# A change to a kernel

A Trainium2 kernel in Tile for eight cores. Each change is traced through the code before it is run; then its result is given, and at the end why.

## The inputs

From the reference program:

~~~python
D_MODEL = 2048
BATCH = 1
SEQ = 256
DEPTH = 2
PLE_DIM = 256
D_FF = 4 * D_MODEL
N_EVEN = (DEPTH + 1) // 2
N_ODD = DEPTH // 2
NORM_EPS = 1e-6
POOL_WINDOWS = (2, 4, 8, 16)
POOL_GROUP = D_MODEL // 16
POOL_WIDTH = POOL_GROUP * len(POOL_WINDOWS)
GLA_HEADS = 4
GLA_WIDTH = D_MODEL - POOL_WIDTH
GLA_DV = GLA_WIDTH // GLA_HEADS
GLA_DK = GLA_DV // 2
GLA_QK = GLA_HEADS * GLA_DK
GLA_GATE_RANK = 16
GLA_TAU = 16.0
GLA_CHUNK = 64
EVEN_SPLITS = (POOL_WIDTH, POOL_WIDTH + GLA_QK, POOL_WIDTH + 2 * GLA_QK,
               POOL_WIDTH + 2 * GLA_QK + GLA_WIDTH, POOL_WIDTH + 2 * GLA_QK + 2 * GLA_WIDTH)
EVEN_IN = POOL_WIDTH + 2 * GLA_QK + 2 * GLA_WIDTH + GLA_GATE_RANK
EVEN_MIX = POOL_WIDTH + GLA_WIDTH
RWKV_HEAD = 64
RWKV_WIDTH = D_MODEL // 2
RWKV_HEADS = RWKV_WIDTH // RWKV_HEAD
RWKV_DECAY_RANK = 64
RWKV_A_RANK = 64
RWKV_GATE_RANK = 160
RWKV_IN = 3 * RWKV_WIDTH + RWKV_DECAY_RANK + RWKV_A_RANK + RWKV_GATE_RANK
RWKV_LN_EPS = 64e-5
DIL_HEAD = 128
~~~

The reference program's inputs, by name, type and shape, before any split over the cores:

~~~text
x: bfloat16 [1, 256, 2048]
p: bfloat16 [2, 1, 256, 256]
norm_mix_pre: bfloat16 [2, 2048]
norm_mix_post: bfloat16 [2, 2048]
norm_ffn_pre: bfloat16 [2, 2048]
norm_ffn_post: bfloat16 [2, 2048]
ev_w_in: bfloat16 [1, 2048, 5136]
ev_w_out: bfloat16 [1, 2048, 2048]
pool_w: bfloat16 [1, 4, 128, 128]
pool_scale: bfloat16 [1, 512]
gla_gate_w2: bfloat16 [1, 16, 768]
gla_gate_b: bfloat16 [1, 768]
gla_norm: bfloat16 [1, 384]
od_w_in: bfloat16 [1, 2048, 6432]
od_w_out: bfloat16 [1, 2048, 2048]
rwkv_mu: bfloat16 [1, 3360]
rwkv_w0: bfloat16 [1, 1024]
rwkv_w2: bfloat16 [1, 64, 1024]
rwkv_a0: bfloat16 [1, 1024]
rwkv_a2: bfloat16 [1, 64, 1024]
rwkv_g2: bfloat16 [1, 160, 1024]
rwkv_k_k: bfloat16 [1, 1024]
rwkv_k_a: bfloat16 [1, 1024]
rwkv_r_k: bfloat16 [1, 16, 64]
rwkv_ln_w: bfloat16 [1, 1024]
rwkv_ln_b: bfloat16 [1, 1024]
ffn_up: bfloat16 [2, 2048, 8192]
ffn_down: bfloat16 [2, 8192, 2048]
ple_proj: bfloat16 [2, 256, 2048]
ple_gate: bfloat16 [2, 2048, 2048]
ple_norm: bfloat16 [2, 2048]
~~~

## The kernel

This version passes the check below. Parts that the changes do not touch are left out, as marked.

~~~python
import contextlib
import numpy as np
from concourse import mybir, bass
A8 = ("core_a", "core_b", "hbm")
BF = mybir.dt.bfloat16
F32 = mybir.dt.float32
ALU = mybir.AluOpType
ACT = mybir.ActivationFunctionType
AX = mybir.AxisListType
GROUPS = [list(range(8))]
D = 2048
EPS = 1e-6
def input_shard_spec():
    return {
        "norm_mix_post": (None, A8),
        "norm_ffn_pre": (None, A8),
        "norm_ffn_post": (None, A8),
        "ple_norm": (None, A8),
        "ev_w_out": (None, None, A8),
        "od_w_out": (None, None, A8),
        "ffn_up": (None, None, A8),
        "ffn_down": (None, A8, None),
# ... lines 23 to 69 left out
    mult = (
        ((qi - kj) <= 128).astype(np.float64)
        + ((qi - kj) % 4 == 0)
        + ((qi - kj) % 16 == 0)
    ) * (kj <= qi)
# ... lines 75 to 78 left out
def kernel(tc, ins, outs):
# ... lines 80 to 94 left out
    ):
        cnt = [0]
        phase = [None]
        GLOBAL = set("xT R Rx Rb st allst tot rs_v XG0 XG1 xg0 xg1 sq ysb ptmp nv pv e4 gg projh xgp ygg pa pb0 pb1 pc pb_in".split())
        phases = contextlib.ExitStack()
        def enter(name):
            phases.close()
            phase[0] = phases.enter_context(tc.sbuf_pool(name=name, bufs=1))
        enter("mixer0")
        scopes = contextlib.ExitStack()
        def T(shape, dt=BF, tag=None, bufs=1, pool=None):
            cnt[0] += 1
            pool = pool or (sb if tag in GLOBAL else phase[0])
            return pool.tile(shape, dt, name=f"t{cnt[0]}_{tag or 'x'}", tag=tag or f"t{cnt[0]}", bufs=bufs)
        def ACC():
            cnt[0] += 1
            return pacc.tile([128, 512], F32, name=f"acc{cnt[0]}", tag="acc")
        def PS(dt=F32):
            cnt[0] += 1
            return pst.tile([128, 512 if dt == F32 else 1024], dt, name=f"ps{cnt[0]}", tag="ps")
        def mm(o, l, r, start=True, stop=True):
            return nc.tensor.matmul(o, l, r, start=start, stop=stop, skip_group_check=True)
        fill_bank = pfill.tile([128, 512], F32, name="fill_bank", tag="fill")
        def fill(n):
            for _ in range(n):
                mm(fill_bank[:], ones[:], ones[:, 0:1].to_broadcast([128, 512]))
        xga = [sb.tile([128, 8, 256], BF, name=f"xga{j}", tag=f"xga{j}") for j in range(2)]
        xgb = [sb.tile([128, 8, 256], BF, name=f"xgb{j}", tag=f"xgb{j}") for j in range(2)]
        ul = sb.tile([128, 8, 256], BF, name="ul", tag="ul")
        NST = 10
        stbuf = [sb.tile([128, 8, 2], F32, name=f"stb{i}", tag=f"stb{i}") for i in range(NST)]
        NSEM = NST + 2 * 14 + 2
# ... lines 127 to 129 left out
        def landing():
            turn[0] ^= 1
            return xga if turn[0] else xgb
        def bcast(dst, src, pattern, kind="repeat"):
            recv = cc.sems[nsem[0]]
            nsem[0] += 1
            inc = cc.remote_dma_broadcast_einops(dst, src, remote_sem=recv, **{kind: pattern})
            cc.wait_inc(recv, inc, acquire=[dst])
        flight = []
        gate_on = [None, 0]
        def gate_loads(inst, depth=3):
            gate_on[0], gate_on[1] = inst.ins.name, depth
        pv = nc.vector.partition_id()
        def load(dst, src, depth=3):
# ... lines 144 to 150 left out
            for name in after:
                tc.add_manual_dep(
# ... lines 153 to 158 left out
        def small(dst, src):
            nc.sync.dma_start(out=dst, in_=src)
        mats = cp.tile([128, 7 * 128], BF, name="mats")
# ... lines 162 to 170 left out
        identf = cp.tile([128, 128], F32, name="identf")
        xown = T([128, 2, 256], tag="xown")
        ones = cp.tile([128, 128], BF, name="ones")
        nc.vector.memset(ones[:], 1.0)
        cmat = cp.tile([128, 128], BF, name="cmat")
        onesf = cp.tile([128, 256], F32, name="onesf")
        nc.vector.memset(onesf[:], 1.0)
        neghalf = cp.tile([128, 4], F32, name="neghalf")
# ... lines 179 to 186 left out
        def wtile(name, width, tag=None):
            return wp.tile([128, 16, width], BF, name=name, tag=tag or name)
        def two(v):
            return v.rearrange("(t p) -> t p", p=128)
        def one(v):
            return v.rearrange("(t p) -> t p", t=1)
# ... lines 193 to 220 left out
        def prow(names, src, width=128):
            r = nrow[0]
            for i, nm in enumerate(names):
                rows[nm] = r + i
            small(pb_in[r : r + len(names), 0:width], src)
            nrow[0] += len(names)
# ... lines 227 to 231 left out
        wo_p = wp.tile([128, 4, 256], BF, name="wo_p", tag="wo_p")
        load(wo_p[:], ins["ev_w_out"][0][0:512].rearrange("(t p) f -> p t f", p=128))
        wo_g = wp.tile([96, 16, 256], BF, name="wo_g", tag="wo")
        load(wo_g[:], ins["ev_w_out"][0][512:2048].rearrange("(t p) f -> p t f", p=96))
        ups, downs = {}, {}
        def load_ups(l, which=range(4)):
            us = ins["ffn_up"][l].rearrange("(r j p) f -> p j r f", j=2, p=128)
            ups.setdefault(l, [])
            for j in range(2):
                for h in range(2):
                    if j * 2 + h not in which:
                        continue
                    t = wp.tile([128, 4, 1024], BF, name=f"up{l}{j}{h}", tag="ffn", bufs=7)
                    for q in range(2):
                        load(t[:, 2 * q : 2 * q + 2, :], us[:, j, h * 4 + 2 * q : h * 4 + 2 * q + 2, :])
                    ups[l].append(t)
        def load_downs(l, qs):
            ds_ = ins["ffn_down"][l].rearrange("(t p) f -> p t f", p=128)
            for q in qs:
                t = wp.tile([128, 2, 2048], BF, name=f"dn{l}{q}", tag="ffn", bufs=7)
                for e in range(2):
                    load(t[:, e, :], ds_[:, q * 2 + e, :])
                downs.setdefault(l, []).append(t)
        def load_ple(l):
            pj = wp.tile([128, 2, 256], BF, name=f"pj{l}", tag="pj", bufs=1)
            load(pj[:], ins["ple_proj"][l].rearrange("(t p) f -> p t f", p=128))
            pn = wp.tile([128, 2, 256], BF, name=f"pn{l}", tag="pn", bufs=1)
            load(pn[:], ins["p"][l][0].rearrange("(t p) f -> p t f", p=128))
            g = wp.tile([128, 16, 256], BF, name=f"pg{l}", tag="pg", bufs=1)
            for q in range(2):
                load(g[:, 8 * q : 8 * q + 8, :], ins["ple_gate"][l].rearrange("(t p) f -> p t f", p=128)[:, 8 * q : 8 * q + 8, :])
            return g, pj, pn
# ... lines 264 to 296 left out
        def nat_stats(parts, ncol=2):
            ps = PS()
            for t in range(2):
                for i, s in enumerate(parts):
                    P = s.shape[0]
                    mm(ps[:, t : t + 1], s[:, t * 128 : (t + 1) * 128], ones[0:P, 0:1], i == 0, i == len(parts) - 1)
            return ps
        last_st = [None]
        def gather_stats(parts):
            ps = nat_stats(parts)
            st = T([128, 2], F32, tag="st", bufs=2)
            last_st[0] = nc.vector.tensor_copy(st[:], ps[:, 0:2])
            allst = stbuf[nst[0]]
            nst[0] += 1
            bcast(allst[:], st[:], "R p f -> S p R f")
            return allst
        def total(allst):
            tot = T([128, 2], F32, tag="tot", bufs=2)
            nc.vector.tensor_reduce(tot[:], allst[:].rearrange("p r t -> p t r"), AX.X, ALU.add)
            return tot
        def rsqrt(dst, src, mul, eps, n=2):
            v = T([128, 4], F32, tag="rs_v", bufs=2)
            nc.vector.tensor_scalar(v[:, 0:n], src, mul, eps, ALU.mult, ALU.add)
            nc.gpsimd.tensor_tensor(dst, v[:, 0:n], neghalf[:, 0:n], ALU.pow)
        def row_bcast(r, P=128):
            ps = PS()
            for t in range(2):
                mm(ps[0:P, t * 128 : (t + 1) * 128], r[:, t : t + 1].to_broadcast([128, P]), identf[:])
            return ps
# ... lines 326 to 334 left out
        R = T([128, 2], F32, tag="R", bufs=2)
        rsqrt(R[:], ss0[:], 1.0 / D, EPS)
        XG = landing()
# ... lines 338 to 353 left out
        def own_x():
            tp = PS(BF)
            for j in range(2):
                for t in range(2):
                    nc.tensor.transpose(
                        tp[:, j * 256 + t * 128 : j * 256 + (t + 1) * 128], xown[:, t, j * 128 : (j + 1) * 128], ident
                    )
            xT = T([128, 2, 256], F32, tag="xT", bufs=2)
            nc.vector.tensor_copy(xT[:].rearrange("p j t -> p (j t)"), tp[:, 0:512])
            return xT
# ... lines 364 to 368 left out
        def load_params(l):
            n = 18 if l == 0 else nrow[0]
            pps = PS(BF)
            nc.tensor.transpose(pps[:, 0:n], pb_in[0:n, :], ident[0:n, 0:n])
            pbs[l] = T([128, 64], F32, tag=f"pb{l}")
            nc.vector.tensor_copy(pbs[l][:, 0:n], pps[:, 0:n])
        def P(name, i=0, n=128):
            if name in crows:
                return pc[0:n, crows[name] + i : crows[name] + i + 1]
            r = rows[name] + i
            return (pbs[1] or pbs[0])[0:n, r : r + 1]
        def P2(name):
            r = rows[name]
            return (pbs[1] or pbs[0])[:, r : r + 2]
        fill(4)
        rps = row_bcast(R)
        Rb = T([128, 256], F32, tag="Rb", bufs=2)
        nc.vector.tensor_copy(Rb[:], rps[:, 0:256])
        ORDER = [(j, r) for j in range(2) for r in range(8)]
        def projT(ps, w, c0, m, XG):
            for i, (j, r) in enumerate(ORDER):
                mm(ps, w[:, 2 * r + j, c0 : c0 + m], XG[j][:, r, :], i == 0, i == 15)
        def projN(ps, w, c0, n, XG, t):
            for i, (j, r) in enumerate(ORDER):
                mm(ps, XG[j][:, r, t * 128 : (t + 1) * 128], w[:, 2 * r + j, c0 : c0 + n], i == 0, i == 15)
        def norm_of(allst):
            v = T([128, 2], F32, tag="nv", bufs=2)
            nc.vector.tensor_scalar(v[:], total(allst)[:], 1.0 / D, EPS, ALU.mult, ALU.add)
            return v
        def prescale(xT, gnext):
            xgp = T([128, 2, 256], F32, tag="xgp")
            for j in range(2):
                nc.gpsimd.tensor_scalar(xgp[:, j, :], xT[:, j, :], P(gnext, j), None, ALU.mult)
            return xgp
        def send_xg(make):
            XG = landing()
            for j in range(2):
                xg = T([128, 256], tag=f"xg{j}", bufs=2)
                make(j, xg[:])
                bcast(XG[j][:], xg[:], "R p f -> S p R f")
            return XG
        def x_stats(xn_):
            sq = T([128, 2, 256], tag="sq", bufs=2)
            for j in range(2):
                nc.scalar.activation(sq[:, j, :], xn_[:, j, :], ACT.Square)
            return lambda: gather_stats([sq[:, 0, :], sq[:, 1, :]])
        def post_pre(yps, gpost, gnext, xT, e4=None):
            with tc.manual_schedule(engines={mybir.EngineType.Activation, mybir.EngineType.DVE}):
                return post_pre_(yps, gpost, gnext, xT, e4)
        def post_pre_(yps, gpost, gnext, xT, e4):
# ... lines 419 to 437 left out
            R = T([128, 2], F32, tag="R", bufs=2)
# ... lines 439 to 442 left out
            def make(j, dst):
                tmp = T([128, 256], F32, tag="ptmp", bufs=2)
                nc.vector.tensor_tensor(tmp[:], rb[:, 0:256], ygg[:, j, :], ALU.mult)
                nc.vector.tensor_tensor(dst, tmp[:], xgp[:, j, :], ALU.add)
            XG = send_xg(make)
# ... lines 448 to 453 left out
        def ffn_ple(l, xT, XG, xst, last):
            enter(f"ffn{l}")
            accs = [ACC() for _ in range(4)]
            H = T([128, 8, 256], tag="H")
# ... lines 458 to 486 left out
            for j in range(2):
                snd = T([128, 8, 256], tag="snd", bufs=2)
                for dp in range(4):
                    if j == 1 and dp == 3:
                        red = mm(fill_bank[:, 0:256], ident, recvs[0][:, 0, :])
                        XA = landing()
                        for jj in range(2):
                            xa = T([128, 256], tag=f"xg{jj}", bufs=2)
                            i_ = nc.vector.tensor_scalar(xa[:], xT[:, jj, :], P(f"ple_norm{l}", jj), None, ALU.mult)
                            tc.add_manual_dep(
# ... lines 497 to 567 left out
            def gate_mm(ps, X, j, m):
                for r in range(8):
                    mm(
                        ps[:, m * 256 : (m + 1) * 256],
                        pg[:, 2 * r + j, m * 128 : (m + 1) * 128],
                        X[j][:, r, :],
                        j == 0 and r == 0 and m == 0,
                        j == 1 and r == 7,
                    )
# ... lines 577 to 581 left out
            R = T([128, 2], F32, tag="R", bufs=2)
            nc.gpsimd.tensor_tensor(R[:], v[:], neghalf[:, 0:2], ALU.pow)
            YG = landing()
# ... lines 585 to 617 left out
            def gate(m):
                z = T([128, 256], F32, tag="zz", bufs=2)
                nc.vector.tensor_tensor(z[:], gpb[:, m * 256 : (m + 1) * 256], rr[:], ALU.mult)
                nc.vector.tensor_tensor(z[:], z[:], ta[:, m, :], ALU.add)
                nc.scalar.activation(th[:, m, :], z[:], ACT.Tanh, scale=0.5)
            def update(m):
                gp = T([128, 256], F32, tag="gp", bufs=2)
                nc.vector.scalar_tensor_tensor(gp[:], th[:, m, :], 1.0, projh[:, m, :], ALU.add, ALU.mult)
                nc.vector.tensor_tensor(xn_[:, m, :], gp[:], xT[:, m, :], ALU.add)
# ... lines 627 to 636 left out
            with tc.manual_schedule(engines={mybir.EngineType.Activation, mybir.EngineType.DVE}):
                XG = landing()
# ... lines 639 to 652 left out
        def load_rest0():
            load_downs(0, range(4))
            ple[0] = load_ple(0)
            W1["kq"] = wtile("o_kq", 256, "w_k")
            W1["rv"] = wtile("o_rv", 256, "w_q")
            W1["lr"] = wload(wtile("o_lr", 36, "w_u"), pid * 36 + 3072, 36)
            W1["k"] = wload(W1["kq"], pid * 128 + 1024, 128)
            W1["r"] = wload(W1["rv"], pid * 128, 128)
            W1["v"] = wload(wtile("o_v", 128, "w_v"), pid * 128 + 2048, 128)
        def load_rest1():
            W1["kd"] = wload(wtile("o_kd", 128, "w_g"), pid * 128 + 3360 + 1024, 128)
            odd = T([128, 1024], F32, tag="oddc", pool=wp)
            load(odd[:], c_odd[:, :])
            W1["odd"] = odd
            W1["qd"] = wload(W1["kq"], pid * 128 + 3360, 128, 128)
            W1["vd"] = wload(W1["rv"], pid * 128 + 3360 + 2048, 128, 128)
        def wload(t, off, width, c0=0):
            ow = ins["od_w_in"][0].rearrange("(t p) f -> p t f", p=128)
            for h in range(2):
                load(t[:, h * 8 : h * 8 + 8, c0 : c0 + width], ow[:, h * 8 : h * 8 + 8, bass.ds(off, width)])
            return t, c0
# ... lines 674 to 700 left out
        UN = ul[:, :, 0:128]
# ... lines 702 to 713 left out
        nc.vector.tensor_tensor(Dd[:], Bc[:], Bc[:, :, 63:64].to_broadcast([96, 4, 128]), ALU.subtract)
        nc.vector.tensor_scalar(Dd[:], Dd[:], 1280.0, -1280.0, ALU.min, ALU.max)
        Eq = T([96, 2, 256], F32, tag="Eq")
        Ek = T([96, 2, 256], F32, tag="Ek")
        dflat = Dd[:].rearrange("p (d t) i -> p d (t i)", d=2)
        ff = T([96, 2], F32, tag="ff")
        nc.scalar.activation(ff[:], fx[:], ACT.Exp, scale=1.0 / 16)
        nc.scalar.activation(Ek[:], dflat, ACT.Exp, scale=-1.0 / 16)
        nc.scalar.activation(Eq[:], dflat, ACT.Exp, scale=1.0 / 16)
        Rb2 = Rb[0:96, :].unsqueeze(1).to_broadcast([96, 2, 256])
        kps = ACC()
        for d in range(2):
# ... lines 726 to 738 left out
        for d in range(2):
            nc.vector.tensor_scalar(q1[:, d, :], qh[:, d, 128:256], ff[:, d : d + 1], None, ALU.mult)
        vps = ACC()
        for t in range(2):
            projN(vps[:, t * 256 : t * 256 + 192], w_v, 0, 192, XG, t)
        vn = T([128, 2, 192], tag="vn")
        for t in range(2):
            nc.scalar.activation(vn[:, t, :], vps[:, t * 256 : t * 256 + 192], ACT.Copy, scale=R[:, t : t + 1])
        PM = T([128, 4, 256], tag="PM")
        pls = []
        for half in range(2):
# ... lines 750 to 757 left out
            pl = T([128, 512], tag="pl", bufs=2)
            nc.scalar.copy(pl[:], ps[:])
            pls.append(pl)
        aps = PS()
# ... lines 762 to 771 left out
        nc.vector.tensor_tensor(at0[:, 0:128], aps[:, 0:128], causal, ALU.mult)
        nc.scalar.copy(at0[:, 128:256], aps[:, 128:256])
        ops_ = ACC()
        for d in range(2):
            mm(ops_[0:96, d * 256 : (d + 1) * 256], vn[:, 0, d * 96 : (d + 1) * 96], at0[:], True, False)
            mm(ops_[0:96, d * 256 + 128 : (d + 1) * 256], vn[:, 1, d * 96 : (d + 1) * 96], at1[:], False, True)
        sqo = T([96, 2, 256], tag="sqo")
        nc.scalar.activation(sqo[:].rearrange("p d t -> p (d t)"), ops_[0:96, :], ACT.Square)
        allst = gather_stats([sqo[:, 0, :], sqo[:, 1, :]])
        gate_loads(last_st[0])
# ... lines 782 to 791 left out
        MX = [t[0:96] for t in landing()]
        def send_mx(d):
            mx = T([96, 256], tag="mx", bufs=2)
            i_ = nc.vector.tensor_tensor(mx[:], rbo[0:96, 0:256], og[:, d, :], ALU.mult)
            bcast(MX[d], mx[:], "R p f -> S p R f")
            return i_
        for d in range(2):
            nc.vector.tensor_tensor(gs[:, d, :], gps[d][0:96, 0:256], Rb[0:96, :], ALU.mult)
            nc.scalar.activation(thg[:, d, :], gs[:, d, :], ACT.Tanh, scale=0.5)
            if d == 1:
                rbo = row_bcast(Ro, 96)
# ... lines 803 to 818 left out
        for half in range(2):
# ... lines 820 to 823 left out
            for e in range(2):
                g = half * 2 + e
                nc.scalar.activation(PM[:, g, :], ps2[:, e * 256 : (e + 1) * 256], ACT.Copy, scale=P("pool_scale", g))
        xT = own_x()
        load_params(0)
# ... lines 829 to 847 left out
        enter("mixer1")
        o_lr, o_k, o_r, o_v = (W1[n] for n in ("lr", "k", "r", "v"))
        load_params(1)
        nc.vector.scalar_tensor_tensor(cmat[:], block, -1.0 / 64, ident, ALU.mult, ALU.add)
        def proj(w, n):
            ps = PS()
            projT(ps[0:n, 0:256], w[0], w[1], n, XG)
            return ps
        zsh = [T([128, 257], F32, tag=f"zsh{i}") for i in range(2)]
        for z in zsh:
            nc.gpsimd.memset(z[:, 0:1], 0.0)
        EL = T([128, 4, 65], F32, tag="EL")
        wde = T([128, 4, 65], F32, tag="wde")
        nc.gpsimd.memset(wde[:, :, 0:1], 0.0)
        one_at = T([128, 4, 65], F32, tag="one_at")
        nc.gpsimd.memset(one_at[:], 0.0)
        nc.gpsimd.memset(one_at[:, :, 0:1], 1.0)
        c05t = T([128, 1], F32, tag="c05t")
        nc.gpsimd.memset(c05t[:], -0.5 * float(np.exp(-0.5)))
        g2ps = PS()
        for s in range(5):
            mm(g2ps[:, 0:1], g2p[:, s, :], ones[0:36, 0:1], s == 0, s == 4)
        g2s = T([128, 1], F32, tag="g2s")
        nc.vector.tensor_copy(g2s[:], g2ps[:, 0:1])
        turn_z = [0]
        def shift(ps, n, muname, dst, eng=None):
            z = zsh[turn_z[0] % 2]
            turn_z[0] += 1
            nc.vector.tensor_tensor(z[0:n, 1:257], ps[0:n, 0:256], Rb[0:n, :], ALU.mult)
            dlt = T([128, 256], F32, tag="dsh", bufs=1)
            (eng or nc.vector).tensor_tensor(dlt[0:n, :], z[0:n, 0:256], z[0:n, 1:257], ALU.subtract)
            return nc.vector.scalar_tensor_tensor(dst, dlt[0:n, :], P(muname, 0, n), z[0:n, 1:257], ALU.mult, ALU.add)
        m1 = scopes.enter_context(contextlib.ExitStack())
        m1.enter_context(tc.manual_schedule(engines={mybir.EngineType.Activation, mybir.EngineType.DVE}))
        hw0 = T([128, 3], F32, tag="hw0")
        nc.vector.tensor_scalar(hw0[:, 2:3], P("k_a"), 0.5, None, ALU.mult)
        nc.vector.tensor_scalar(hw0[:, 0:1], P("w0"), 0.5, None, ALU.mult)
        nc.vector.tensor_scalar(hw0[:, 1:2], P("a0"), 0.5, None, ALU.mult)
        xst = xst()
        lrp = proj(o_lr, 36)
        lrs = T([128, 256], F32, tag="rp_s")[0:36]
        nc.scalar.copy(lrs, lrp[0:36, 0:256])
        nv = norm_of(xst)
        R = T([128, 2], F32, tag="Rx", bufs=2)
        nc.gpsimd.tensor_tensor(R[:], nv[:], neghalf[:, 0:2], ALU.pow)
        rps = row_bcast(R)
        Rb = T([128, 256], F32, tag="Rb", bufs=2)
        z_ = zsh[0]
        nc.vector.tensor_tensor(z_[0:36, 1:257], rps[0:36, 0:256], lrs, ALU.mult)
        nc.scalar.copy(Rb[:], rps[:, 0:256])
        turn_z[0] += 1
        dlt0 = T([128, 256], F32, tag="dsh", bufs=1)
        nc.vector.tensor_tensor(dlt0[0:36, :], z_[0:36, 0:256], z_[0:36, 1:257], ALU.subtract)
        lr = T([36, 256], tag="lr")
        gate_loads(
            nc.vector.scalar_tensor_tensor(lr[:], dlt0[0:36, :], P("mu_lr", 0, 36), z_[0:36, 1:257], ALU.mult, ALU.add)
        )
        LR = ul[0:36]
        bcast(LR, lr[:], "R p f -> S p R f")
        load_rest1()
        o_kd, o_qd, o_vd, odd = (W1[n] for n in ("kd", "qd", "vd", "odd"))
        cosT, sinT, logm = odd[:, 0:256], odd[:, 256:512], odd[:, 512:1024]
        wo1 = wp.tile([128, 16, 256], BF, name="wo1", tag="wo")
        for q in range(2):
            load(wo1[:, 8 * q : 8 * q + 8, :], ins["od_w_out"][0].rearrange("(t p) f -> p t f", p=128)[:, 8 * q : 8 * q + 8, :])
        load_ups(1)
        def proj_part(ps, w, lo, hi):
            for i, (j, r) in list(enumerate(ORDER))[lo:hi]:
                mm(ps, w[0][:, 2 * r + j, w[1] : w[1] + 128], XG[j][:, r, :], i == 0, i == 15)
        kT = T([128, 256], F32, tag="kT", bufs=1)
        rL = T([128, 2, 256], F32, tag="ysb")
        rT = rL[:, 0, :]
        shift(proj(o_k, 128), 128, "mu_k", kT[:])
        vps = ACC()
        proj_part(vps[:, 0:256], o_v, 0, 6)
        def head_nat(parts):
            ps = PS()
            for t in range(2):
                mm(ps[:, 2 * t : 2 * t + 2], parts[:, t * 128 : (t + 1) * 128], block[:, 0:128:64])
            return ps
        def head_row(r):
            ps = PS()
            for t in range(2):
                for h in range(2):
                    mm(
                        ps[64 * h : 64 * h + 64, t * 128 : (t + 1) * 128],
                        r[:, 2 * t + h : 2 * t + h + 1].to_broadcast([128, 64]),
                        identf[:],
                    )
            return ps
        c05 = -0.5 * float(np.exp(-0.5))
        lth = T([36, 2, 256], tag="lth")
        nc.scalar.activation(lth[:], LR[:, 0:2, :], ACT.Tanh)
        kk0 = T([128, 256], F32, tag="kk0")
        nc.vector.tensor_scalar(kk0[:], kT[:], P("k_k"), None, ALU.mult)
        sqk = T([128, 256], tag="sqk")
        nc.scalar.activation(sqk[:], kT[:], ACT.Square, scale=P("k_k"))
        wps = ACC()
        for s in range(3):
            mm(wps[:, 256:512], a2p[:, s, :], LR[:, 1 + s, :], s == 0, s == 2)
        for s in range(2):
            mm(wps[:, 0:256], w2p[:, s, :], lth[:, s, :], s == 0, s == 1)
        hs = head_nat(sqk)
        proj_part(vps[:, 0:256], o_v, 6, 16)
        lw = T([128, 256], F32, tag="lw")
        ga = T([128, 2, 256], F32, tag="ygg")
        gT = ga[:, 0, :]
        aT = ga[:, 1, :]
        nc.scalar.activation(lw[:], wps[:, 0:256], ACT.Tanh, bias=hw0[:, 0:1], scale=0.5)
        nc.scalar.activation(
            wde[:, :, 1:65], lw[:].rearrange("p (c i) -> p c i", c=4), ACT.Exp, bias=c05t[:, 0:1], scale=c05
        )
        nc.scalar.activation(aT, wps[:, 256:512], ACT.Tanh, bias=hw0[:, 1:2], scale=0.5)
        lsg = T([36, 5, 256], tag="lsg")
        nc.scalar.activation(lsg[:], LR[:, 3:8, :], ACT.Tanh, scale=0.5)
        ksum = T([128, 4], F32, tag="ksum")
        nc.vector.tensor_scalar(ksum[:], hs[:, 0:4], 1e-24, None, ALU.max)
        krs = T([128, 4], F32, tag="krs")
        nc.gpsimd.tensor_tensor(krs[:], ksum[:], neghalf[:], ALU.pow)
        kr = head_row(krs)
        nc.vector.tensor_tensor_scan(
            EL[:].rearrange("p c i -> p (c i)"),
            wde[:].rearrange("p c i -> p (c i)"),
            one_at[:].rearrange("p c i -> p (c i)"),
            0.0,
            ALU.mult,
            ALU.add,
        )
        km1 = T([128, 256], F32, tag="ptmp", bufs=2)
        nc.gpsimd.tensor_scalar(km1[:], aT, -1.0, hw0[:, 2:3], ALU.add, ALU.mult)
        vT = T([128, 256], tag="vT")
        rp = PS()
        proj_part(rp[:, 0:256], o_r, 0, 8)
        bb = T([128, 2, 256], F32, tag="projh")
        lgT, Bt = bb[:, 0, :], bb[:, 1, :]
        def rope_a(ps):
            s = T([128, 256], F32, tag="rp_s", bufs=1)
            nc.vector.tensor_tensor(s[:], ps[:, 0:256], Rb[:], ALU.mult)
            sbf = T([128, 256], tag="rp_b", bufs=1)
            nc.scalar.copy(sbf[:], s[:])
            b_ = T([128, 256], F32, tag="rp_c", bufs=1)
            nc.gpsimd.tensor_tensor(b_[:], s[:], cosT, ALU.mult)
            return b_, sbf
        def rope_b(b_, sbf, dst):
            p2 = PS()
            mm(p2[:, 0:256], rot, sbf[:])
            a_ = T([128, 256], F32, tag="rp_a", bufs=1)
            nc.vector.tensor_tensor(a_[:], p2[:, 0:256], sinT, ALU.mult)
            nc.vector.tensor_tensor(dst, a_[:], b_[:], ALU.add)
        def r4(ap):
            return ap.rearrange("p (c i) -> p c i", c=4)
        AR = T([128, 2, 2, 128], tag="AR")
        ARa = AR[:, :, 0, :].rearrange("p t (e i) -> p t e i", e=2)
        ARr = AR[:, :, 1, :].rearrange("p t (e i) -> p t e i", e=2)
        kkA = T([128, 256], F32, tag="Lp")
        nc.vector.scalar_tensor_tensor(kkA[:], aT, 1.0, kk0[:], ALU.add, ALU.mult)
        kkP = T([128, 4, 64], F32, tag="kk")
        nc.vector.scalar_tensor_tensor(kkP[:], r4(kk0[:]), -1.0, EL[:, :, 0:64], ALU.mult, ALU.mult)
        eN = T([128, 256], F32, tag="sm")
        nc.vector.reciprocal(r4(eN[:]), EL[:, :, 1:65])
        nc.vector.scalar_tensor_tensor(kkA[:], kkA[:], 0.5, eN[:], ALU.mult, ALU.mult)
        km = T([128, 256], F32, tag="km")
        nc.gpsimd.tensor_tensor(km1[:], km1[:], kT[:], ALU.mult)
        nc.gpsimd.tensor_tensor(km[:], km1[:], kT[:], ALU.add)
        nc.vector.tensor_tensor(
            AR[:, :, 0, :], kr[:, 0:256].rearrange("p (t i) -> p t i", t=2), kkP[:].rearrange("p (t e) i -> p t (e i)", e=2), ALU.mult
        )
        bh = T([128, 256], tag="bh")
        nc.vector.tensor_tensor(bh[:], kr[:, 0:256], kkA[:], ALU.mult)
        zv = zsh[0]
        nc.vector.tensor_tensor(zv[:, 1:257], vps[:, 0:256], Rb[:], ALU.mult)
        dlv = T([128, 256], F32, tag="dsh", bufs=1)
        nc.gpsimd.tensor_tensor(dlv[:], zv[:, 0:256], zv[:, 1:257], ALU.subtract)
        kh1 = T([128, 256], tag="kh1")
        nc.vector.tensor_tensor(kh1[:], km[:], eN[:], ALU.mult)
        kd = T([128, 256], tag="kd")
        combos = [(t, h) for h in range(2) for t in range(2)]
        def hp(h):
            return slice(64 * h, 64 * h + 64)
        def mk(m, n=2):
            return m.unsqueeze(1).to_broadcast([128, n, 128])
        MM = T([128, 2, 2, 2, 128], tag="MM")
        NKt = T([128, 4, 128], tag="NKt")
        RBK = T([128, 2, 4, 128], tag="RBK")
        pairmask = mats[:, 256:768].rearrange("p (a b i) -> p a b i", a=2, b=2)[:, :, 0:1, :].to_broadcast([128, 2, 2, 128])
        pbs_ = [ACC(), ACC()]
        for h in range(2):
            for t in range(2):
                ts_ = slice(t * 128, (t + 1) * 128)
                mm(pbs_[h][:, t * 128 : (t + 1) * 128], bh[hp(h), ts_], AR[hp(h), t, 0, :])
                mm(pbs_[h][:, (2 + t) * 128 : (3 + t) * 128], AR[hp(h), t, 0, :], bh[hp(h), ts_])
        pks = [PS(), PS()]
        for h in range(2):
            for t in range(2):
                ts_ = slice(t * 128, (t + 1) * 128)
                mm(pks[h][:, t * 128 : (t + 1) * 128], kh1[hp(h), ts_], AR[hp(h), t, 0, :])
        for h in range(2):
            nc.vector.tensor_tensor(
                MM[:, h], pbs_[h][:].rearrange("p (a t i) -> p a t i", a=2, t=2), pairmask, ALU.mult
            )
        Mt = [MM[:, h, 0, t, :] for t, h in combos]
        Mn = [MM[:, h, 1, t, :] for t, h in combos]
        nc.vector.scalar_tensor_tensor(vT[:], dlv[:], P("mu_v"), zv[:, 1:257], ALU.mult, ALU.add)
        for h in range(2):
            nc.vector.tensor_tensor(
                NKt[:, 2 * h : 2 * h + 2, :], pks[h][:, 0:256].rearrange("p (e i) -> p e i", e=2), mk(m_st), ALU.mult
            )
        proj_part(rp[:, 0:256], o_r, 8, 16)
        rsb = T([128, 256], F32, tag="rp_a")
        nc.scalar.copy(rsb[:], rp[:, 0:256])
        nat = {}
        tpn = PS(BF)
        for t in range(2):
            nc.tensor.transpose(tpn[:, t * 128 : (t + 1) * 128], bh[:, t * 128 : (t + 1) * 128], ident)
            nc.tensor.transpose(tpn[:, (2 + t) * 128 : (3 + t) * 128], kh1[:, t * 128 : (t + 1) * 128], ident)
        natbk = T([128, 4, 128], tag="nat_bk")
        nc.scalar.copy(natbk[:].rearrange("p t c -> p (t c)"), tpn[:, 0:512])
        natv = T([128, 2, 128], tag="nat_v")
        nat["v"], nat["b"], nat["k"] = natv, natbk[:, 0:2, :], natbk[:, 2:4, :]
        def centre_v():
            vcp = PS()
            for t in range(2):
                mm(vcp[:, t * 128 : (t + 1) * 128], vT[:, t * 128 : (t + 1) * 128], cmat[:])
            nc.scalar.copy(natv[:].rearrange("p t c -> p (t c)"), vcp[:, 0:256])
        def r_shift():
            z = zsh[1]
            nc.gpsimd.tensor_tensor(z[:, 1:257], rsb[:], Rb[:], ALU.mult)
            d_ = T([128, 256], F32, tag="dsh", bufs=1)
            nc.gpsimd.tensor_tensor(d_[:], z[:, 0:256], z[:, 1:257], ALU.subtract)
            nc.vector.scalar_tensor_tensor(rT, d_[:], P("mu_r"), z[:, 1:257], ALU.mult, ALU.add)
            nc.vector.tensor_tensor(
                ARr, rT.rearrange("p (t e i) -> p t e i", t=2, e=2), EL[:, :, 1:65].rearrange("p (t e) i -> p t e i", e=2), ALU.mult
            )
        def r_gram():
            for h in range(2):
                pr = PS()
                for t in range(2):
                    ts_ = slice(t * 128, (t + 1) * 128)
                    mm(pr[:, t * 128 : (t + 1) * 128], bh[hp(h), ts_], AR[hp(h), t, 1, :])
                    mm(pr[:, (2 + t) * 128 : (3 + t) * 128], kh1[hp(h), ts_], AR[hp(h), t, 1, :])
                nc.vector.tensor_tensor(RBK[:, h], pr[:].rearrange("p (e i) -> p e i", e=4), mk(m_sti, 4), ALU.mult)
        def gate_half():
            gg_ps = PS()
            for s in range(5):
                mm(gg_ps[:, 0:256], g2p[:, s, :], lsg[:, s, :], s == 0, s == 4)
            nc.vector.tensor_scalar(gT, gg_ps[:, 0:256], g2s[:, 0:1], 0.5, ALU.add, ALU.mult)
            nc.gpsimd.tensor_scalar(lgT, gT, P("ln_w"), None, ALU.mult)
        qd = T([128, 256], tag="qd")
        rkb = T([128, 256], tag="sqk")
        def bonus_in():
            rkm = T([128, 256], F32, tag="ptmp", bufs=2)
            nc.gpsimd.tensor_tensor(rkm[:], rT, km[:], ALU.mult)
            nc.gpsimd.tensor_scalar(rkb[:], rkm[:], P("r_k"), None, ALU.mult)
        PT = T([128, 2, 256], tag="PT")
        pns = []
        def dil_scores(t):
            n = 128 * (t + 1)
            sp = PS()
            mm(sp[:, 0:n], qd[:, t * 128 : (t + 1) * 128], kd[:, 0:n])
            sm = T([128, 256], F32, tag="sm", bufs=1)
            nc.vector.scalar_tensor_tensor(
                sm[:, 0:n], sp[:, 0:n], 128.0**-0.5, logm[:, t * 256 : t * 256 + n], ALU.mult, ALU.add
            )
            mx = T([128, 1], F32, tag="smx", bufs=2)
            nc.vector.tensor_reduce(mx[:], sm[:, 0:n], AX.X, ALU.max, negate=True)
            pe = T([128, 256], F32, tag="spe", bufs=1)
            ls = T([128, 1], F32, tag="sl", bufs=2)
            nc.scalar.activation(pe[:, 0:n], sm[:, 0:n], ACT.Exp, bias=mx[:, 0:1], accum_out=ls[:, 0:1])
            rl = T([128, 1], F32, tag="srl", bufs=2)
            nc.vector.reciprocal(rl[:], ls[:])
            pn_ = T([128, 256], tag="spn", bufs=2)
            nc.vector.tensor_scalar(pn_[:, 0:n], pe[:, 0:n], rl[:, 0:1], None, ALU.mult)
            pns.append(pn_)
        def dil_transpose(t):
            pn_ = pns[t]
            tp = PS(BF)
            for j in range(t + 1):
                nc.tensor.transpose(tp[:, j * 128 : (j + 1) * 128], pn_[:, j * 128 : (j + 1) * 128], ident)
            for j in range(t + 1):
                nc.scalar.copy(PT[:, j, t * 128 : (t + 1) * 128], tp[:, j * 128 : (j + 1) * 128])
        def dil_out():
            dps = PS()
            mm(dps[:, 0:256], vd[:, 0, :], PT[:, 0, :], True, False)
            mm(dps[:, 128:256], vd[:, 1, :], PT[:, 1, 128:256], False, True)
            do = T([128, 256], tag="do")
            nc.scalar.copy(do[:], dps[:, 0:256])
            bcast(DO[:], do[:], "R p f -> S p R f")
        DO, CO = landing()
        vd = T([128, 2, 128], tag="vd")
        def dil_values(t):
            vps = PS()
            projN(vps[:, 0:128], o_vd[0], o_vd[1], 128, XG, t)
            nc.scalar.activation(vd[:, t, :], vps[:, 0:128], ACT.Copy, scale=R[:, t : t + 1])
        def bonus_out():
            bps_ = PS()
            mm(bps_[:, 0:256], block, rkb[:])
            bon = T([128, 256], F32, tag="kk0")
            nc.vector.tensor_tensor(bon[:], bps_[:, 0:256], vT[:], ALU.mult)
            nc.vector.scalar_tensor_tensor(Bt, bon[:], P("ln_b"), gT, ALU.add, ALU.mult)
        xacc = ACC()
        for i, (t, h) in enumerate(combos):
            mm(xacc[:, i * 128 : i * 128 + 64], AR[:, t, 0, :], ident[:, hp(h)], i == 0, False)
        X = None
        for lev in range(6):
            if lev < 5:
                sqt = ACC()
                sqn = ACC() if lev < 4 else None
                for i in range(4):
                    mm(sqt[:, i * 128 : (i + 1) * 128], Mn[i], Mt[i])
                for i in range(4 if sqn is not None else 0):
                    mm(sqn[:, i * 128 : (i + 1) * 128], Mt[i], Mn[i])
                Mt2 = T([128, 4, 128], tag="Mtn", bufs=2)
                nc.vector.tensor_copy(Mt2[:].rearrange("p i s -> p (i s)"), sqt[:])
                if lev == 0:
                    centre_v()
                    for i, (t, h) in enumerate(combos):
                        mm(xacc[:, i * 128 + 64 : (i + 1) * 128], NKt[:, i, :], nat["v"][:, t, hp(h)], False, False)
                if sqn is not None:
                    Mn2 = T([128, 4, 128], tag="Mnn", bufs=2)
                    nc.scalar.copy(Mn2[:].rearrange("p i s -> p (i s)"), sqn[:])
                if lev == 0:
                    X = T([128, 4, 128], tag="X", bufs=2)
                    nc.scalar.copy(X[:].rearrange("p i s -> p (i s)"), xacc[:])
                    r_shift()
                    kps_ = PS()
                    proj_part(kps_[:, 0:256], o_kd, 0, 8)
            for i in range(4):
                mm(xacc[:, i * 128 : (i + 1) * 128], Mt[i], X[:, i, :], False, lev == 5)
            Xn = T([128, 4, 128], tag="X", bufs=2)
            nc.scalar.copy(Xn[:].rearrange("p i s -> p (i s)"), xacc[:])
            X = Xn
            if lev == 0:
                proj_part(kps_[:, 0:256], o_kd, 8, 16)
                kds = rope_a(kps_)
            elif lev == 1:
                r_gram()
                bonus_in()
                qps_ = PS()
                proj_part(qps_[:, 0:256], o_qd, 0, 6)
                rope_b(*kds, kd[:])
            elif lev == 2:
                proj_part(qps_[:, 0:256], o_qd, 6, 16)
                qds = rope_a(qps_)
            elif lev == 3:
                gate_half()
                rope_b(*qds, qd[:])
            elif lev == 4:
                dil_scores(0)
                bonus_out()
            if lev < 5:
                Mt = [Mt2[:, i, :] for i in range(4)]
                if sqn is not None:
                    Mn = [Mn2[:, i, :] for i in range(4)]
        RBt = [RBK[:, h, t, :] for t, h in combos]
        RKt = [RBK[:, h, 2 + t, :] for t, h in combos]
        qps1 = PS()
        for t in range(2):
            for h in range(2):
                i = 2 * h + t
                mm(qps1[hp(h), t * 128 : (t + 1) * 128], X[:, i, 0:64], RBt[i])
# ... lines 1208 to 1223 left out
        dil_values(0)
        pend = [EL[:, c, 64:65] for c in range(4)]
        Z = T([128, 64], tag="Z", bufs=3)
        nc.vector.tensor_scalar(Z[:], fhp[0][:, 64:128], pend[0], None, ALU.mult)
# ... lines 1228 to 1230 left out
        for c in (1, 2):
            b0 = (c // 2) * 128
            nc.scalar.copy(Ft[:, c, :], fhp[c % 2][:, b0 : b0 + 64])
            nc.scalar.activation(Hs[:, c, :], fhp[c % 2][:, b0 + 64 : b0 + 128], ACT.Copy, scale=pend[c])
        nc.vector.tensor_tensor(Qt[:], qps1[:, 0:256].rearrange("p (t i) -> p t i", t=2), AR[:, :, 1, :], ALU.add)
        yT = ACC()
# ... lines 1237 to 1242 left out
        for c in range(3):
            if c > 0:
# ... lines 1245 to 1249 left out
                Z = Zn
            else:
                dil_scores(1)
            if c == 1:
                dil_values(1)
# ... lines 1255 to 1264 left out
        sqy = T([128, 256], tag="sqy")
        nc.scalar.activation(sqy[:], yT[:, 0:256], ACT.Square)
        At = T([128, 256], F32, tag="lw")
        nc.vector.tensor_tensor(At[:], yT[:, 0:256], lgT, ALU.mult)
        hv = head_nat(sqy)
        yr = T([128, 4], F32, tag="yr")
        rsqrt(yr[:], hv[:, 0:4], 1.0 / 64, 64e-5, 4)
# ... lines 1272 to 1304 left out
        XO = landing()
# ... lines 1306 to 1311 left out
~~~

## The check

Each version is built for the chip and then run in the instruction-level simulator with its race detector on. The run must end, and the outputs must be finite and agree with the reference within bounds. A version can fail by a data race, a semaphore race, a deadlock, NaN or inf, wrong values, a read of memory that it has not written, or a refusal by the build. The simulator fills memory that was never written with NaN and refuses most reads of bytes that still belong to an earlier tile. Tile gives a tile its slot at its first write; tiles of one tag take their slots in the order in which the code first writes them, while other ready work may be reordered; a deadlock over slots is found when the kernel is built.

## Change 1, to the kernel above

~~~diff
--- before.py
+++ after.py
@@ -857,13 +857,7 @@
         for z in zsh:
             nc.gpsimd.memset(z[:, 0:1], 0.0)
         EL = T([128, 4, 65], F32, tag="EL")
-        wde = T([128, 4, 65], F32, tag="wde")
-        nc.gpsimd.memset(wde[:, :, 0:1], 0.0)
-        one_at = T([128, 4, 65], F32, tag="one_at")
-        nc.gpsimd.memset(one_at[:], 0.0)
-        nc.gpsimd.memset(one_at[:, :, 0:1], 1.0)
-        c05t = T([128, 1], F32, tag="c05t")
-        nc.gpsimd.memset(c05t[:], -0.5 * float(np.exp(-0.5)))
+        nc.gpsimd.memset(EL[:, :, 0:1], 1.0)
         g2ps = PS()
         for s in range(5):
             mm(g2ps[:, 0:1], g2p[:, s, :], ones[0:36, 0:1], s == 0, s == 4)
@@ -939,42 +933,41 @@
         lth = T([36, 2, 256], tag="lth")
         nc.scalar.activation(lth[:], LR[:, 0:2, :], ACT.Tanh)
         kk0 = T([128, 256], F32, tag="kk0")
-        nc.vector.tensor_scalar(kk0[:], kT[:], P("k_k"), None, ALU.mult)
-        sqk = T([128, 256], tag="sqk")
-        nc.scalar.activation(sqk[:], kT[:], ACT.Square, scale=P("k_k"))
+        nc.gpsimd.tensor_scalar(kk0[:], kT[:], P("k_k"), None, ALU.mult)
         wps = ACC()
         for s in range(3):
             mm(wps[:, 256:512], a2p[:, s, :], LR[:, 1 + s, :], s == 0, s == 2)
         for s in range(2):
             mm(wps[:, 0:256], w2p[:, s, :], lth[:, s, :], s == 0, s == 1)
-        hs = head_nat(sqk)
-        proj_part(vps[:, 0:256], o_v, 6, 16)
         lw = T([128, 256], F32, tag="lw")
         ga = T([128, 2, 256], F32, tag="ygg")
         gT = ga[:, 0, :]
         aT = ga[:, 1, :]
         nc.scalar.activation(lw[:], wps[:, 0:256], ACT.Tanh, bias=hw0[:, 0:1], scale=0.5)
-        nc.scalar.activation(
-            wde[:, :, 1:65], lw[:].rearrange("p (c i) -> p c i", c=4), ACT.Exp, bias=c05t[:, 0:1], scale=c05
-        )
+        sqk = T([128, 256], tag="sqk")
+        nc.scalar.activation(sqk[:], kT[:], ACT.Square, scale=P("k_k"))
+        proj_part(vps[:, 0:256], o_v, 6, 12)
+        hs = head_nat(sqk)
+        proj_part(vps[:, 0:256], o_v, 12, 16)
         nc.scalar.activation(aT, wps[:, 256:512], ACT.Tanh, bias=hw0[:, 1:2], scale=0.5)
+        L = T([128, 4, 64], F32, tag="L")
+        ksum = T([128, 4], F32, tag="ksum")
+        for c in range(4):
+            nc.vector.tensor_tensor_scan(
+                L[:, c, :], onesf[:, 0:64], lw[:, c * 64 : (c + 1) * 64], 0.0, ALU.add, ALU.add
+            )
+            if c == 2:
+                nc.vector.tensor_scalar(ksum[:], hs[:, 0:4], 1e-24, None, ALU.max)
+        eN = T([128, 256], F32, tag="sm")
+        nc.scalar.activation(EL[:, :, 1:65], L[:], ACT.Exp, scale=c05)
+        nc.scalar.activation(eN[:], L[:].rearrange("p c i -> p (c i)"), ACT.Exp, scale=-c05)
+        krs = T([128, 4], F32, tag="krs")
+        nc.gpsimd.tensor_tensor(krs[:], ksum[:], neghalf[:], ALU.pow)
+        km1 = T([128, 256], F32, tag="ptmp", bufs=2)
+        nc.gpsimd.tensor_scalar(km1[:], aT, -1.0, hw0[:, 2:3], ALU.add, ALU.mult)
         lsg = T([36, 5, 256], tag="lsg")
         nc.scalar.activation(lsg[:], LR[:, 3:8, :], ACT.Tanh, scale=0.5)
-        ksum = T([128, 4], F32, tag="ksum")
-        nc.vector.tensor_scalar(ksum[:], hs[:, 0:4], 1e-24, None, ALU.max)
-        krs = T([128, 4], F32, tag="krs")
-        nc.gpsimd.tensor_tensor(krs[:], ksum[:], neghalf[:], ALU.pow)
         kr = head_row(krs)
-        nc.vector.tensor_tensor_scan(
-            EL[:].rearrange("p c i -> p (c i)"),
-            wde[:].rearrange("p c i -> p (c i)"),
-            one_at[:].rearrange("p c i -> p (c i)"),
-            0.0,
-            ALU.mult,
-            ALU.add,
-        )
-        km1 = T([128, 256], F32, tag="ptmp", bufs=2)
-        nc.gpsimd.tensor_scalar(km1[:], aT, -1.0, hw0[:, 2:3], ALU.add, ALU.mult)
         vT = T([128, 256], tag="vT")
         rp = PS()
         proj_part(rp[:, 0:256], o_r, 0, 8)
@@ -999,13 +992,16 @@
         AR = T([128, 2, 2, 128], tag="AR")
         ARa = AR[:, :, 0, :].rearrange("p t (e i) -> p t e i", e=2)
         ARr = AR[:, :, 1, :].rearrange("p t (e i) -> p t e i", e=2)
+        zv = zsh[0]
+        nc.vector.tensor_tensor(zv[:, 1:257], vps[:, 0:256], Rb[:], ALU.mult)
         kkA = T([128, 256], F32, tag="Lp")
         nc.vector.scalar_tensor_tensor(kkA[:], aT, 1.0, kk0[:], ALU.add, ALU.mult)
+        dlv = T([128, 256], F32, tag="dsh", bufs=1)
+        nc.vector.tensor_tensor(dlv[:], zv[:, 0:256], zv[:, 1:257], ALU.subtract)
         kkP = T([128, 4, 64], F32, tag="kk")
         nc.vector.scalar_tensor_tensor(kkP[:], r4(kk0[:]), -1.0, EL[:, :, 0:64], ALU.mult, ALU.mult)
-        eN = T([128, 256], F32, tag="sm")
-        nc.vector.reciprocal(r4(eN[:]), EL[:, :, 1:65])
         nc.vector.scalar_tensor_tensor(kkA[:], kkA[:], 0.5, eN[:], ALU.mult, ALU.mult)
+        nc.vector.scalar_tensor_tensor(vT[:], dlv[:], P("mu_v"), zv[:, 1:257], ALU.mult, ALU.add)
         km = T([128, 256], F32, tag="km")
         nc.gpsimd.tensor_tensor(km1[:], km1[:], kT[:], ALU.mult)
         nc.gpsimd.tensor_tensor(km[:], km1[:], kT[:], ALU.add)
@@ -1014,10 +1010,6 @@
         )
         bh = T([128, 256], tag="bh")
         nc.vector.tensor_tensor(bh[:], kr[:, 0:256], kkA[:], ALU.mult)
-        zv = zsh[0]
-        nc.vector.tensor_tensor(zv[:, 1:257], vps[:, 0:256], Rb[:], ALU.mult)
-        dlv = T([128, 256], F32, tag="dsh", bufs=1)
-        nc.gpsimd.tensor_tensor(dlv[:], zv[:, 0:256], zv[:, 1:257], ALU.subtract)
         kh1 = T([128, 256], tag="kh1")
         nc.vector.tensor_tensor(kh1[:], km[:], eN[:], ALU.mult)
         kd = T([128, 256], tag="kd")
@@ -1036,6 +1028,11 @@
                 ts_ = slice(t * 128, (t + 1) * 128)
                 mm(pbs_[h][:, t * 128 : (t + 1) * 128], bh[hp(h), ts_], AR[hp(h), t, 0, :])
                 mm(pbs_[h][:, (2 + t) * 128 : (3 + t) * 128], AR[hp(h), t, 0, :], bh[hp(h), ts_])
+        natv = T([128, 2, 128], tag="nat_v")
+        vcp = PS()
+        for t in range(2):
+            mm(vcp[:, t * 128 : (t + 1) * 128], vT[:, t * 128 : (t + 1) * 128], cmat[:])
+        nc.scalar.copy(natv[:].rearrange("p t c -> p (t c)"), vcp[:, 0:256])
         pks = [PS(), PS()]
         for h in range(2):
             for t in range(2):
@@ -1047,7 +1044,6 @@
             )
         Mt = [MM[:, h, 0, t, :] for t, h in combos]
         Mn = [MM[:, h, 1, t, :] for t, h in combos]
-        nc.vector.scalar_tensor_tensor(vT[:], dlv[:], P("mu_v"), zv[:, 1:257], ALU.mult, ALU.add)
         for h in range(2):
             nc.vector.tensor_tensor(
                 NKt[:, 2 * h : 2 * h + 2, :], pks[h][:, 0:256].rearrange("p (e i) -> p e i", e=2), mk(m_st), ALU.mult
@@ -1062,13 +1058,7 @@
             nc.tensor.transpose(tpn[:, (2 + t) * 128 : (3 + t) * 128], kh1[:, t * 128 : (t + 1) * 128], ident)
         natbk = T([128, 4, 128], tag="nat_bk")
         nc.scalar.copy(natbk[:].rearrange("p t c -> p (t c)"), tpn[:, 0:512])
-        natv = T([128, 2, 128], tag="nat_v")
         nat["v"], nat["b"], nat["k"] = natv, natbk[:, 0:2, :], natbk[:, 2:4, :]
-        def centre_v():
-            vcp = PS()
-            for t in range(2):
-                mm(vcp[:, t * 128 : (t + 1) * 128], vT[:, t * 128 : (t + 1) * 128], cmat[:])
-            nc.scalar.copy(natv[:].rearrange("p t c -> p (t c)"), vcp[:, 0:256])
         def r_shift():
             z = zsh[1]
             nc.gpsimd.tensor_tensor(z[:, 1:257], rsb[:], Rb[:], ALU.mult)
@@ -1159,7 +1149,6 @@
                 Mt2 = T([128, 4, 128], tag="Mtn", bufs=2)
                 nc.vector.tensor_copy(Mt2[:].rearrange("p i s -> p (i s)"), sqt[:])
                 if lev == 0:
-                    centre_v()
                     for i, (t, h) in enumerate(combos):
                         mm(xacc[:, i * 128 + 64 : (i + 1) * 128], NKt[:, i, :], nat["v"][:, t, hp(h)], False, False)
                 if sqn is not None:
@@ -1177,27 +1166,28 @@
             nc.scalar.copy(Xn[:].rearrange("p i s -> p (i s)"), xacc[:])
             X = Xn
             if lev == 0:
-                proj_part(kps_[:, 0:256], o_kd, 8, 16)
+                proj_part(kps_[:, 0:256], o_kd, 8, 12)
+            elif lev == 1:
+                proj_part(kps_[:, 0:256], o_kd, 12, 16)
                 kds = rope_a(kps_)
-            elif lev == 1:
                 r_gram()
                 bonus_in()
+            elif lev == 2:
                 qps_ = PS()
-                proj_part(qps_[:, 0:256], o_qd, 0, 6)
+                proj_part(qps_[:, 0:256], o_qd, 0, 8)
                 rope_b(*kds, kd[:])
-            elif lev == 2:
-                proj_part(qps_[:, 0:256], o_qd, 6, 16)
+            elif lev == 3:
+                proj_part(qps_[:, 0:256], o_qd, 8, 16)
                 qds = rope_a(qps_)
-            elif lev == 3:
+            elif lev == 4:
                 gate_half()
                 rope_b(*qds, qd[:])
-            elif lev == 4:
-                dil_scores(0)
-                bonus_out()
             if lev < 5:
                 Mt = [Mt2[:, i, :] for i in range(4)]
                 if sqn is not None:
                     Mn = [Mn2[:, i, :] for i in range(4)]
+        dil_scores(0)
+        bonus_out()
         RBt = [RBK[:, h, t, :] for t, h in combos]
         RKt = [RBK[:, h, 2 + t, :] for t, h in combos]
         qps1 = PS()
~~~

### Trace

1. The hunks in order.
 - Setup: drops `wde`, `one_at`, `c05t` and their memsets; adds a GpSimd memset of `EL[:, :, 0:1]` to 1.0.
 - Decay: `kk0` moves to GpSimd; `sqk` goes after `lw`; `o_v` is split 6–12 and 12–16 around `hs`; new `L` (1 KiB per partition), four scans, `EL` and `eN` become Exp activations; `ksum`, `krs`, `km1` move.
 - Keys: `zv`, `dlv`, `vT` move earlier, `dlv` goes from GpSimd to DVE; the reciprocal goes.
 - `centre_v` is inlined ahead of `pks` (tag `ps`) and its definition and its call at level 0 go.
 - Level loop: `kps_` is split 0–8, 8–12, 12–16; the rope, gram and gate work shifts one level later; `dil_scores(0)` and `bonus_out()` go after the loop.

2. Does the new recurrence give the same decay? Before, column 0 had factor 0 and addend 1, so `EL[:, c, 0]` was 1 and each later column multiplied by exp(c05·lw + c05). Now each scan starts at 0.0 with `onesf` and `lw` under add, add: L_0 = 1 + lw_0, L_1 = 2 + lw_0 + lw_1, and L_63 = 64 + the sum of 64 values. Exp with `scale=c05` gives exp(c05·Σ(1+lw)), the product of the old factors. All four chunks restart, as the zero columns made them do. The values agree.

3. Can `eN` overflow? `lw` is a tanh, so L_63 lies between 0 and 128. c05 is -0.5·0.6065 = -0.303, so the largest exponent of `eN` is about 38.8, near 7e16, well inside fp32. The smallest `EL` is its inverse. The Trainium skill's ScalarE page gives exp errors up to 165 ULP over [1,2), and says 187 computed from the tables over [-10,10]; that is around 2e-5 relative, below the rounding of the bf16 tiles `bh`, `kh1` and `AR` that take these values. `eN` is now an independent Exp rather than a reciprocal, so EL·eN departs from 1 by that order only.

4. Are all bytes of `EL`, `L` and `onesf` written before use? The memset covers column 0 of the four rows, and `nc.scalar.activation(EL[:, :, 1:65], L[:], ...)` covers columns 1 to 64: 65 of 65. `L[:, c, :]` for c = 0..3 covers 4 × 64. `nc.vector.memset(onesf[:], 1.0)` fills 256 columns, of which the new scans read 64. `lw` is full from the Tanh. `kkP` reads columns 0:64, `ARr` 1:65 and `pend` column 64, all covered.

5. Are the names and operands in place? `c05` is set just above `lth`, before both Exps; the printed uses of `wde`, `one_at` and `c05t` are all removed. `hw0[:, 2:3]` is written before `km1`. `kk0` on GpSimd takes SBUF `kT` and a `[128,1]` SBUF scalar, the form `rkb` also has, and no PSUM. `dlv` on DVE reads only SBUF. `zv` reads `vps` on DVE, with one PSUM input. The scans' inputs both start at partition 0, so the VectorE quadrant hazard is absent. The outputs are fp32 SBUF.

6. Can DVE and Activation, held in written order, wait on each other? Activation: `lth`, `lw`, `sqk`, `aT`, `EL`, `eN`, `lsg`, `natv`, `rsb`, `natbk`. DVE: scans 0, 1, 2, `ksum`, scan 3, `zv`, `kkA`, `dlv`, `kkP`, `kkA`, `vT`, `AR`, `bh`, `kh1`, `MM`, `NKt`. `ksum` wants `hs`, which wants `sqk`; that comes right after `lw`, ahead of anything that wants scan 3. `EL` wants scan 3, which wants only `lw` and earlier DVE work. `kkP` wants `EL`; `AR` wants `kr` from `krs` from `ksum`. `natv` wants `vT` through PE, and `vT` wants nothing after `eN`. Every edge points backwards in the merged list.

7. What of the `ps` slots around the inlined `vcp`? First writes run `hs`, `kr`, `rp`, `vcp`, `pks[0]`, `pks[1]`, `tpn`. The slot count is in left-out lines; three is taken for the trace. `hs` is freed by `ksum`, so `vcp` gets its slot while `rp` lives. `kr` is freed by `bh`, giving `pks[0]` a slot; `natv` frees `vcp` for `pks[1]`. `rp` stays until `rsb`, which follows the 8–16 matmuls. With two slots the chain is `kr` → `vcp` → `pks[0]` → `pks[1]`, each freed by an op that does not wait for the next tile, so no cycle appears there either.

8. And the `acc` tiles? `ffn_ple` holds four at once, so at least four slots exist. `vps`, `wps`, `pbs_[0]`, `pbs_[1]` fill four; `xacc` needs one, and `wps` is freed by `aT`, `vps` by `zv`, both now at or before their old places. `sqt` and `sqn` then take freed slots: at level 0 `pbs_` is freed by `MM`.

9. Do the split accumulation groups stay intact? `o_v` runs 0–6, 6–12, 12–16, with start only at i = 0 and stop at i = 15. `hs` is another bank. `kps_` runs 0–8, 8–12, 12–16 and `qps_` 0–8, 8–16: no index is missed or repeated. `xacc` gets its clear at i = 0 of the identity matmuls; at level 0 the `NKt` matmuls write columns 64:128 after `natv` exists, as `nat["v"]` is still set before the loop.

10. The loop by levels. Level 0: `kps_` to index 11. Level 1: its last four, `rope_a`, then `r_gram`'s two `pr` tiles; DVE frees `kps_` before the gram reads. Level 2: `qps_` starts and `rope_b(*kds, ...)` takes `p2`; two live. Level 3: `qps_` ends and `qds` is made after `kds` was used, so the single `rp_s`, `rp_b`, `rp_c` slots turn over. Level 4: `gate_half` and `qd`. Level 5: none. After it, `dil_scores(0)` has `qd` and `kd`, and `bonus_out` has `gT` (level 4), `rkb` (level 1) and `vT`. `dil_scores(1)` still follows, so `pns` keeps its order.

11. Which single-slot tags changed order? `dsh`: `dlv` is last read by `vT`, then `d_` in `r_shift` takes it. `sm`: `eN` is last read by `kh1`, long before `sm` in `dil_scores`. `kk0`: read by `kkA` and `kkP`, then `bon`. `zsh[0]`: rewritten by `zv` after the low-rank shift's reads; `turn_z` gave the k shift `zsh[1]`, which `r_shift` takes later. `ptmp`: `km1` first, `rkm` second, order kept. SBUF shrinks: about 2 KiB of `wde` and `one_at` go for 1 KiB of `L`.

12. No remote semaphore, broadcast or `gate_loads` line changes, so no wait lost its increment. The riskiest new access is `natv` copied from `vcp` ahead of `pks`, because a late `vT` would stall Activation; the line `nc.vector.scalar_tensor_tensor(vT[:], dlv[:], P("mu_v"), zv[:, 1:257], ALU.mult, ALU.add)`, now before `bh`, closes it. The left-out lines 1208 to 1264 hold slot use that cannot be traced. No fault was found, so the forecast is a pass.

Verdict before the run: it passes the check (chance of passing: 88 in 100).

### Result

The version passed the check.

## Why change 1 passed

A near version read memory that it had not written, or went out of bounds:

~~~text
concourse.bass_interp.WorkerFailure: Worker process crashed during simulation: 1 (exit code 1), 2 (exit code 1), 3 (exit code 1), 4 (exit code 1), 5 (exit code 1), 6 (exit code 1), 7 (exit code 1), 8 (exit code 1)
Worker 1 raised RuntimeError: Attempt to read data for sbuf tensor t179_EL_1403 (id: 175) accessed memory that's potentially conflicting with
- t108_H_812 (line 108, id: 112)
(The other workers' errors are in this exception's `raised`, and on stderr.)
~~~

From that version to this one:

~~~diff
--- before.py
+++ after.py
@@ -858,4 +858,5 @@
             nc.gpsimd.memset(z[:, 0:1], 0.0)
         EL = T([128, 4, 65], F32, tag="EL")
+        nc.gpsimd.memset(EL[:, :, 0:1], 1.0)
         g2ps = PS()
         for s in range(5):
~~~

The new code most easily breaks at column 0 of `EL`. Before the change, one scan over all 4 × 65 columns wrote `EL` whole, with `wde`'s zero and `one_at`'s one making column 0 equal to 1. Now `nc.scalar.activation(EL[:, :, 1:65], L[:], ACT.Exp, scale=c05)` writes columns 1 to 64 only. The first reader of column 0 is `kkP`, through `EL[:, :, 0:64]`; without another writer, four of the columns it reads have no value.

`nc.gpsimd.memset(EL[:, :, 0:1], 1.0)` is that writer. It supplies the 1.0 that starts each chunk's product, and Tile orders `kkP` behind it.

The near version differs by that one line. Its message names a read of `t179_EL_1403` whose bytes still conflict with `t108_H_812`, the FFN's `H` tile: unwritten columns of `EL` still belonged to the earlier tenant of that SBUF. The message does not name the reading instruction; `kkP` is the likely one, as the first printed read of column 0.

The rule is the check's own: most reads of bytes that still belong to an earlier tile are refused. On a chip the near version would likely take leftover `H` data as the decay factor (not run).

The trace in hindsight. Step 4 decided it: "The memset covers column 0 of the four rows", 65 of 65 columns before `kkP` reads them.

Step 12 picked another access in "The riskiest new access is `natv` copied from `vcp` ahead of `pks`": the one that the near version breaks is column 0 of `EL`, closed by the memset alone.

Step 1 is false in "the rope, gram and gate work shifts one level later": the rope and gate calls do, but `r_gram()` stays at level 1, as does `bonus_in()`. Step 10 places both as the code does.

Step 7 assumed a slot count of three, because the lines that set it are left out; the pass settles that no slot cycle was built. Step 12 also left the slot use in lines 1208 to 1264 open; the pass settles that no slot cycle was built there.

To carry over. When a scan that filled a whole padded tile is replaced by an op writing a sub-range, list the columns the old op wrote and find a new writer for each one still read, here the pad column of every chunk.
